# Encoder layer with neighbourhood attention, gated delta recurrence and gated feed-forward

A Trainium2 kernel in Tile, and a series of changes to it. Each change is traced through the code, then its result is given.

The kernel projects 512 tokens of width 2048 with `col_tile`, which loads weights on the sync queue, splits them into high and low `F32R` parts and accumulates three products per block in a `pg` bank. Three loops over eight heads form the key and query Gram blocks, the attention heads and the delta-rule values, and the out-projection and a feed-forward in 11 segments follow. Work such as `kq_post`, `attend`, `recur` and `finish_head` is written as generators, which `pump` resumes one step at a time between matmuls, while `lanes` inverts the triangular systems on the Vector engine. Intermediate results pass through DRAM tiles such as `s_gram` and `s_uq`. Semaphores and slots are derived from tile accesses, and `pin` keeps the matmuls and some activations in the order of the code.

## The inputs

The reference program's inputs, by name, type and shape:

~~~text
x_prompt: float32 [1, 256, 2048]
x_sample: float32 [1, 256, 2048]
norm_mix_w: float32 [1, 2048]
w_in: float32 [1, 2048, 7200]
na_rpb: float32 [1, 8, 15, 31]
dn_conv_w: float32 [1, 5, 3072]
dn_A_log: float32 [1, 2, 8]
dn_dt_bias: float32 [1, 2, 8]
dn_norm_w: float32 [1, 128]
w_out: float32 [1, 2048, 2048]
norm_ffn_w: float32 [1, 2048]
w_gate: float32 [1, 2048, 5632]
w_up: float32 [1, 2048, 5632]
w_down: float32 [1, 5632, 2048]
final_norm_w: float32 [2048]
~~~

## The kernel

This version passes the check below.

~~~python
from contextlib import ExitStack
import concourse.bass as bass
import concourse.tile as tile
from concourse import mybir
from concourse.masks import make_identity
from concourse._compat import with_exitstack
F32 = mybir.dt.float32
F32R = mybir.dt.float32r
I32 = mybir.dt.int32
AF = mybir.ActivationFunctionType
ALU = mybir.AluOpType
AX = mybir.AxisListType
PSUM = bass.MemoryType.PSUM
DRAM = bass.MemoryType.DRAM
P = 128
T = 512
D = 2048
KT = D // P
H = 8
NB = 2
L = 256
C = 64
FF = 5632
NFF = FF // P
SEG = 4
NSEG = NFF // SEG
EPS = 1e-6
QSCALE = 128 ** -0.5
BLK = 16
AHEAD = 120
NA_GAP = 8
FIN_GAP = 6
CORE_START = 2
N_GAP = 1
NA_START = 5
LANE_WORK = 1800
def r32(ap):
    return ap.bitcast(F32)
@with_exitstack
def hybrid_encoder(ctx: ExitStack, tc: tile.TileContext, xT, w_in, w_ba, w_out, w_gate,
                   w_up, w_down, nw_mix, nw_ffn, nw_fin, na_bias, conv_w, lane_par,
                   dn_nw, lane_mask, y):
    nc = tc.nc
    act = nc.scalar.activation
    tt = nc.vector.tensor_tensor
    ts = nc.vector.tensor_scalar
    stt = nc.vector.scalar_tensor_tensor
    pin = tc.keep_in_program_order
    def mm(*a, **k):
        pin(nc.tensor.matmul(*a, **k))
    def transpose(*a):
        pin(nc.tensor.transpose(*a))
    cons = ctx.enter_context(tc.tile_pool(name="cons", bufs=1, side="left"))
    wp = ctx.enter_context(tc.tile_pool(name="wp", bufs=2, side="left"))
    xp = ctx.enter_context(tc.tile_pool(name="xp", bufs=1, side="left"))
    dp = ctx.enter_context(tc.tile_pool(name="dp", bufs=1, space=DRAM))
    pg = ctx.enter_context(tc.tile_pool(name="pg", bufs=3, space=PSUM))
    ones = cons.tile([P, P], F32, name="ones")
    nc.vector.memset(ones, 1.0)
    ones_r = cons.tile([P, 1], F32R, name="ones_r")
    nc.vector.tensor_copy(ones_r, ones[:, :1])
    ident = cons.tile([P, P], F32, name="ident")
    make_identity(nc, ident)
    epsc = cons.tile([P, 1], F32, name="epsc")
    nc.vector.memset(epsc, EPS)
    nwm = cons.tile([P, KT], F32, name="nwm")
    nc.gpsimd.dma_start(nwm, nw_mix)
    nwf = cons.tile([P, KT], F32, name="nwf")
    nc.gpsimd.dma_start(nwf, nw_ffn)
    nwl = cons.tile([P, KT], F32, name="nwl")
    nc.gpsimd.dma_start(nwl, nw_fin)
    cw = cons.tile([P, 24, 5], F32, name="cw")
    nc.gpsimd.dma_start(cw, conv_w)
    lpar = cons.tile([P, 2], F32, name="lpar")
    nc.gpsimd.dma_start(lpar, lane_par)
    dnw = cons.tile([P, 1], F32, name="dnw")
    nc.gpsimd.dma_start(dnw, dn_nw)
    s_ba = dp.tile([32, T], F32, name="s_ba")
    s_qq = dp.tile([H, T], F32, name="s_qq")
    s_kq = dp.tile([H, P, 2, T], F32, name="s_kq")
    s_gram = dp.tile([4, H * NB, C, 2, C], F32, name="s_gram")
    s_eg = dp.tile([H * NB, 2, 2, 4, C], F32, name="s_eg")
    s_uq = dp.tile([H * NB, 2, C, 4, 2, C], F32, name="s_uq")
    s_na = dp.tile([H, P, T], F32, name="s_na")
    def split(hi, lo, src, scale=None):
        if scale is None:
            act(out=hi, in_=src, func=AF.Copy)
            tt(lo, src, r32(hi), ALU.subtract)
        else:
            act(out=hi, in_=src, func=AF.Copy, scale=scale)
            stt(lo, src, scale, r32(hi), ALU.mult, ALU.subtract)
    def load_w(src, shape, into=None):
        raw = wp.tile([P] + shape, F32, tag="raw", bufs=3, name="w_raw")
        nc.sync.dma_start(raw, src)
        if into is None:
            hi = wp.tile([P] + shape, F32R, tag="hi", bufs=3, name="w_hi")
            lo = wp.tile([P] + shape, F32R, tag="lo", bufs=3, name="w_lo")
        else:
            hi, lo = into
        with tc.high_priority(offset=AHEAD):
            split(hi, lo, raw)
        return hi, lo
    def mm3(ps, wh, wl, xh, xl, start, stop):
        mm(ps, wh, xh, start=start, stop=False)
        mm(ps, wh, xl, start=False, stop=False)
        mm(ps, wl, xh, start=False, stop=stop)
    def newton_rsqrt(out, x, pool):
        a = pool.tile(list(x.shape), F32, tag="nw", bufs=2, name="nw")
        ai, oi = a.bitcast(I32), out.bitcast(I32)
        ts(ai, x.bitcast(I32), 1, None, ALU.logical_shift_right)
        ts(oi, ai, -1, 0x5f3759df, ALU.mult, ALU.add)
        for _ in range(3):
            tt(a, out, out, ALU.mult)
            stt(a, a, -0.5, x, ALU.mult, ALU.mult)
            stt(out, a, 1.5, out, ALU.add, ALU.mult)
    chains = []
    side = []
    vector_work = []
    def advance(queue):
        while queue:
            try:
                next(queue[0])
                return
            except StopIteration:
                queue.pop(0)
    def pump():
        advance(chains)
        advance(side)
    def pause(n):
        for _ in range(n):
            yield
    def half_gemm(ps, src, xs, start, stop, every=2):
        wh, wl = load_w(src, [8, P])
        for k in range(8):
            mm3(ps, wh[:, k], wl[:, k], xs[k][0], xs[k][1],
                start and k == 0, stop and k == 7)
            if k % every == every - 1:
                pump()
        advance(vector_work)
    def col_tile(src, xs):
        ps = pg.tile([P, T], F32, tag="g", name="ps_g")
        half_gemm(ps, src[0], xs[:8], True, False)
        half_gemm(ps, src[1], xs[8:], False, True)
        return ps
    def rstd_bcast(ssq_ps, out, pool):
        sd = pool.tile([P, T], F32, tag="sq", bufs=2, name="sd")
        act(out=sd, in_=ssq_ps, func=AF.Sqrt, scale=1.0 / D, bias=epsc)
        for i in range(0, T, P):
            nc.vector.reciprocal(out[:, i:i + P], sd[:, i:i + P])
    XH, XL = [], []
    xhi = [xp.tile([P, 8, T], F32R, tag=f"x{i}", name=f"xhi{i}") for i in range(2)]
    xlo = [xp.tile([P, 8, T], F32R, tag=f"x{i + 2}", name=f"xlo{i}") for i in range(2)]
    xs = [(xhi[k // 8][:, k % 8], xlo[k // 8][:, k % 8]) for k in range(KT)]
    cp_cm = tc.tile_pool(name="cp", bufs=1, side="left", reuse_waits="tile")
    cp = cp_cm.__enter__()
    wk_cm = tc.tile_pool(name="wk", bufs=1, side="left", reuse_waits="tile")
    wk = wk_cm.__enter__()
    psm = ctx.enter_context(tc.tile_pool(name="psm", bufs=3, space=PSUM))
    pso = ctx.enter_context(tc.tile_pool(name="pso", bufs=1, space=PSUM))
    def sm_tile():
        return psm.tile([P, T], F32, tag="s", name="ps_s")
    kkq = cp.tile([P, C, 2, C], F32, tag="c", name="kkq")
    rstd = wk.tile([P, T], F32, tag="rstd", name="rstd")
    ini_cm = tc.tile_pool(name="ini", bufs=1, side="right", reuse_waits="tile")
    ini = ini_cm.__enter__()
    xr = []
    ba_raw = wp.tile([P, KT, 32], F32, tag="raw", bufs=3, name="ba_raw")
    for j in range(8):
        t = ini.tile([P, 2, T], F32, tag=f"xr{j}", name="x_raw")
        nc.sync.dma_start(t, xT[j])
        xr.append(t)
        if j == 0:
            nc.sync.dma_start(ba_raw, w_ba)
    bah = wp.tile([P, KT, 32], F32R, tag="hi", bufs=3, name="ba_hi")
    bal = wp.tile([P, KT, 32], F32R, tag="lo", bufs=3, name="ba_lo")
    for j in range(8):
        for i in range(2):
            k = 2 * j + i
            split(xs[k][0], xs[k][1], xr[j][:, i], nwm[:, k:k + 1])
        if j == 0:
            split(bah, bal, ba_raw)
    def token_rstd():
        acc = ini.tile([P, T], F32, tag="acc", name="ssq_acc")
        for k in range(KT):
            sq = acc if k == 0 else ini.tile([P, T], F32, tag="sq", bufs=2, name="x_sq")
            act(out=sq, in_=xr[k // 2][:, k % 2], func=AF.Square)
            if k:
                tt(acc, acc, sq, ALU.add)
        ps = sm_tile()
        mm(ps, ones, acc, start=True, stop=True)
        rstd_bcast(ps, rstd, ini)
        ini_cm.__exit__(None, None, None)
    def evac(ps, tag, bufs=1, pool=None):
        t = (pool or wk).tile([P, T], F32, tag=tag, bufs=bufs, name="ev_" + tag)
        tt(t, ps, rstd, ALU.mult)
        return t
    ps_ba = pso.tile([P, T], F32, tag="o0", name="ps_ba")
    for k in range(KT):
        mm3(ps_ba[:32], bah[:, k], bal[:, k], xs[k][0], xs[k][1], k == 0, k == KT - 1)
    ps_k0 = col_tile(w_in[0], xs)
    ps_q0 = col_tile(w_in[1], xs)
    token_rstd()
    ba = wk.tile([32, T], F32, tag="xi", bufs=2, name="ba")
    tt(ba, ps_ba[:32], rstd[:32], ALU.mult)
    nc.gpsimd.dma_start(s_ba, ba)
    POS = ((0, 3), (1, 2))
    half = (slice(0, 64), slice(64, 128))
    def ranged(ap, pp):
        a = ap.rearrange("p (b c t) -> p b c t", b=NB, c=4)
        return a[:, :, 0:4:3] if pp == 0 else a[:, :, 1:3]
    def conv_silu(ps, ct, out):
        xi = evac(ps, "xi", 2)
        ac = wk.tile([P, T], F32, tag="cacc", bufs=1, name="cacc")
        act(out=ac, in_=xi, func=AF.Copy, scale=cw[:, ct, 2:3])
        x3 = xi.rearrange("p (b t) -> p b t", b=NB)
        a3 = ac.rearrange("p (b t) -> p b t", b=NB)
        for j in (0, 1, 3, 4):
            o = j - 2
            lo, hi = max(0, -o), L - max(0, o)
            stt(a3[:, :, lo:hi], x3[:, :, lo + o:hi + o], cw[:, ct, j:j + 1], a3[:, :, lo:hi],
                ALU.mult, ALU.add)
        o5 = out.rearrange("p (b q c t) -> p b q c t", b=NB, q=2, c=2)
        for pp in range(2):
            pin(act(out=o5[:, :, pp], in_=ranged(ac, pp), func=AF.Silu))
    na_cm = tc.tile_pool(name="na", bufs=1, side="right", reuse_waits="tile")
    na = na_cm.__enter__()
    def kq_post(h, kq, sqh, sql):
        yield from pause(16 if h == 0 else 8)
        for b in range(NB):
            yield
            ps = sm_tile()
            gv = ps[:, :4 * C].rearrange("p (q w t) -> p q w t", q=2, w=2)
            for pp in range(2):
                for hf in range(2):
                    c0 = b * L + pp * P + hf * C
                    mm(gv[half[hf], (pp, 1 - pp)[hf]], kq[:, 0, c0:c0 + C], kq[:, :, c0:c0 + C],
                       start=True, stop=True)
            gs = na.tile([P, 2, 2, C], F32, tag=("kT", "vT")[b], name="gs")
            nc.scalar.copy(gs, gv)
            for hf in range(2):
                nc.gpsimd.dma_start(
                    s_gram[2 * hf:2 * hf + 2, h * NB + b].rearrange("k s w c -> s k (w c)"),
                    gs[half[hf]].rearrange("s k w c -> s k (w c)"))
        yield
        ps = sm_tile()
        mm(ps[:1], ones_r, sqh, start=True, stop=False)
        mm(ps[:1], ones_r, sql, start=False, stop=True)
        qrow = na.tile([32, T], F32, tag="vn", name="qrow")
        q5 = ps[:1].rearrange("p (b q c t) -> p b q c t", b=NB, q=2, c=2)
        for pp in range(2):
            nc.scalar.copy(ranged(qrow[:1], pp), q5[:, :, pp])
        nc.gpsimd.dma_start(s_qq[h], qrow[:1])
        if h == H - 1:
            vector_work.append(lanes())
    ln_cm = tc.tile_pool(name="ln", bufs=1, side="right", reuse_waits="tile")
    ln = ln_cm.__enter__()
    scs = wk.tile([P, 4, 16], F32, tag="scs", name="scs")
    rqs = wk.tile([P, 2, 16], F32, tag="rqs", name="rqs")
    egl = wk.tile([P, P], F32, tag="egl", name="egl")
    def vec(nm, w=C):
        return ln.tile([P, w], F32, tag=nm, name=nm)
    gt = {}
    def gates():
        bl, al = vec("bl"), vec("al")
        for d in range(2):
            for t, src in ((bl, s_ba[d * 8:d * 8 + 8]), (al, s_ba[16 + d * 8:16 + d * 8 + 8])):
                for k in range(4):
                    p0 = d * 64 + k * 16
                    nc.gpsimd.dma_start(
                        t[p0:p0 + 16],
                        src.rearrange("h (b c t) -> (h b) c t", b=NB, c=4)[:, k])
        xa, ax, e, z, z2, sp = vec("xa"), vec("ax"), vec("e"), vec("z"), vec("z2"), vec("sp")
        ts(xa, al, lpar[:, 0:1], None, ALU.add)
        act(out=ax, in_=xa, func=AF.Abs)
        act(out=e, in_=ax, func=AF.Exp, scale=-1.0)
        ea = vec("ea", 1)
        act(out=ea, in_=lpar[:, 1:2], func=AF.Exp)
        ts(z, e, 2.0, None, ALU.add)
        nc.vector.reciprocal(z, z)
        tt(z, z, e, ALU.mult)
        tt(z2, z, z, ALU.mult)
        ts(sp, z2, 1.0 / 17, 1.0 / 15, ALU.mult, ALU.add)
        for n in (13, 11, 9, 7, 5, 3, 1):
            tt(sp, sp, z2, ALU.mult)
            ts(sp, sp, 1.0 / n, None, ALU.add)
        stt(sp, sp, 2.0, z, ALU.mult, ALU.mult)
        stt(sp, xa, 0.0, sp, ALU.max, ALU.add)
        g = vec("g")
        ts(g, sp, ea, -1.0, ALU.mult, ALU.mult)
        on = vec("on")
        nc.vector.memset(on, 1.0)
        G, NG = vec("G"), vec("NG")
        nc.vector.tensor_tensor_scan(G[half[0]], on[half[0]], g[half[0]], 0.0, ALU.mult, ALU.add)
        nc.vector.tensor_tensor_scan(G[half[1], ::-1], on[half[1]], g[half[1], ::-1], 0.0,
                                     ALU.mult, ALU.add)
        ts(NG, G, -1.0, None, ALU.mult)
        tot = vec("tot", 1)
        nc.vector.tensor_copy(tot[half[0]], G[half[0], C - 1:C])
        nc.vector.tensor_copy(tot[half[1]], G[half[1], 0:1])
        beta = vec("beta")
        act(out=beta, in_=bl, func=AF.Exp, scale=-1.0)
        ts(beta, beta, 1.0, None, ALU.add)
        nc.vector.reciprocal(beta, beta)
        kd, eg, el = vec("kd", 2 * C), vec("eg"), vec("el", 1)
        act(out=kd[:, :C], in_=G, func=AF.Exp, scale=-1.0, bias=tot)
        act(out=eg, in_=G, func=AF.Exp)
        act(out=el, in_=tot, func=AF.Exp)
        nc.vector.tensor_copy(kd[:, C:], kd[:, :C])
        dg = vec("dg", P)
        ts(dg, ident, el, None, ALU.mult)
        E = ln.tile([P, C, C], F32, tag="E", name="E")
        nc.gpsimd.memset(E, 0.0)
        gt.update(G=G, NG=NG, beta=beta, kd=kd, eg=eg, dg=dg, E=E)
    def decays(s0, s1):
        G, NG, E = gt["G"], gt["NG"], gt["E"]
        for s in range(s0, s1):
            pin(act(out=E[half[0], s, s:], in_=G[half[0], s:], func=AF.Exp,
                    bias=NG[half[0], s:s + 1]))
            pin(act(out=E[half[1], s, :s + 1], in_=G[half[1], :s + 1], func=AF.Exp,
                    bias=NG[half[1], s:s + 1]))
    def lanes():
        beta, kd, eg, dg, E = (gt[n] for n in ("beta", "kd", "eg", "dg", "E"))
        qq = vec("qq")
        for d in range(2):
            nc.gpsimd.dma_start(kkq[half[d]].rearrange("p s w c -> p (s w c)"),
                                s_gram.rearrange("k n s w c -> (k n) (s w c)"))
        for d in range(2):
            for k in range(4):
                p0 = d * 64 + k * 16
                nc.gpsimd.dma_start(
                    qq[p0:p0 + 16],
                    s_qq.rearrange("h (b c t) -> (h b) c t", b=NB, c=4)[:, k])
        yield
        def norms(src, nm):
            x, s, r = vec(nm + "x"), vec(nm + "s"), vec(nm + "r")
            ts(x, src, EPS, None, ALU.add)
            newton_rsqrt(r, x, ln)
            tt(s, x, r, ALU.mult)
            return s, r
        dgk = kkq.rearrange("p s w c -> p (s w c)")[:, 0:C * 2 * C:2 * C + 1]
        nk, rk = norms(dgk, "nk")
        yield
        nq, rq = norms(qq, "nq")
        yield
        rqd = vec("rqd", 2 * C)
        for i in range(2):
            ts(rqd[:, i * C:i * C + C], rq, QSCALE, None, ALU.mult)
        egkq = ln.tile([P, 2, C], F32, tag="egkq", name="egkq")
        tt(egkq[:, 0], eg, rk, ALU.mult)
        nc.vector.tensor_copy(egkq[:, 1], eg)
        for d in range(2):
            for k in range(4):
                pos = (0, 2, 3, 1)[k]
                p0 = d * 64 + k * 16
                nc.gpsimd.dma_start(s_eg[:, :, d, pos], egkq[p0:p0 + 16])
        Dm, ndm, rb = vec("Dm"), vec("ndm"), vec("rb")
        tt(rb, rk, beta, ALU.mult)
        tt(Dm, rk, rb, ALU.mult)
        ts(ndm, Dm, -1.0, None, ALU.mult)
        yield
        LN = {(0, 0): 0, (0, 1): 16, (0, 2): 64 + 16, (0, 3): 64,
              (1, 0): 64 + 48, (1, 1): 64 + 32, (1, 2): 32, (1, 3): 48}
        for q in range(2):
            sl = slice(q * 32, q * 32 + 32)
            tt(kkq[:, sl, 1], kkq[:, sl, 1], E[:, sl], ALU.mult)
            yield
        h0, h1 = half
        Et = E[h0].rearrange("p s c -> p c s")
        for q in range(4):
            sl = slice(q * 16, q * 16 + 16)
            n = q * 16 + 16
            tt(kkq[h0, sl, 0, :n], kkq[h0, sl, 0, :n], Et[:, sl, :n], ALU.mult)
            tt(kkq[h1, sl, 0, :n], kkq[h1, sl, 0, :n], E[h1, sl, :n], ALU.mult)
            tt(kkq[:, sl, 0, :n], kkq[:, sl, 0, :n], ndm[:, sl, None].broadcast_to([P, 16, n]),
               ALU.mult)
            yield
        ps = sm_tile()
        mm(ps[:, :P], ones, dg, start=True, stop=True)
        nc.scalar.copy(egl, ps[:, :P])
        ps = sm_tile()
        transpose(ps[:, :P], kd, ident)
        transpose(ps[:, P:2 * P], rqd, ident)
        for (hf, st), l0 in LN.items():
            nc.scalar.copy(scs[half[hf], st], ps[half[hf], l0:l0 + 16])
        for hf in range(2):
            for pp in range(2):
                l0 = P + POS[pp][hf] * 16
                nc.scalar.copy(rqs[half[hf], pp], ps[half[hf], l0:l0 + 16])
        yield
        W = ln.tile([P, C, C], F32, tag="E", name="W")
        Wf = W.rearrange("p s c -> p (s c)")
        nc.gpsimd.memset(W, 0.0)
        nc.vector.memset(Wf[half[0], 0:C * C:C + 1], 1.0)
        nc.vector.tensor_copy(Wf[half[1], 0:C * C:C + 1], Dm[half[1]])
        work = 0
        for c in range(1, C):
            for s0 in range(0, c, BLK):
                s1 = min(s0 + BLK, c)
                n, j = s1 - s0, c - s0
                pr = ln.tile([P, BLK * C], F32, tag="prod", bufs=2, name="prod")
                pv = pr[:, :n * j].rearrange("p (s j) -> p s j", j=j)
                tt(pv, W[:, s0:s1, s0:c], kkq[:, c, 0, None, s0:c].broadcast_to([P, n, j]),
                   ALU.mult)
                nc.vector.tensor_reduce(W[:, s0:s1, c], pv, AX.X, ALU.add)
                work += 2 * n * j + 200
            if work > LANE_WORK:
                work = 0
                yield
        for q in range(2):
            sl = slice(q * 32, q * 32 + 32)
            tt(kkq[h0, sl, 0], W[h0, sl], rb[h0, sl, None].broadcast_to([64, 32, C]), ALU.mult)
            yield
            tt(kkq[h1, sl, 0], W[h1, :, sl].rearrange("p s c -> p c s"),
               nk[h1, sl, None].broadcast_to([64, 32, C]), ALU.mult)
            yield
        for (hf, st), l0 in LN.items():
            nc.gpsimd.dma_start(
                s_uq[:, hf, :, st].rearrange("n s w c -> n s (w c)"),
                kkq[l0:l0 + 16].rearrange("p s w c -> p s (w c)"))
    for h in range(H):
        kq = wk.tile([P, 2, T], F32, tag="kq", bufs=2, name="kq")
        ps = ps_k0 if h == 0 else col_tile(w_in[2 * h], xs)
        conv_silu(ps, 8 + h, kq[:, 0])
        ps = ps_q0 if h == 0 else col_tile(w_in[2 * h + 1], xs)
        conv_silu(ps, h, kq[:, 1])
        sq = na.tile([P, T], F32, tag="qT", name="q_sq")
        pin(act(out=sq, in_=kq[:, 1], func=AF.Square))
        sqh = na.tile([P, T], F32R, tag="s0", name="sqh")
        sql = na.tile([P, T], F32R, tag="s1", name="sql")
        split(sqh, sql, sq)
        if h == 0:
            gates()
        if h >= 2:
            decays((h - 2) * 11, min(C, (h - 2) * 11 + 11))
        nc.gpsimd.dma_start(s_kq[h], kq)
        chains.append(kq_post(h, kq, sqh, sql))
    def attend(h, qT, kT, vT):
        bias = na.tile([P, 2, L], F32, tag="bias", bufs=2, name="bias")
        nc.gpsimd.dma_start(bias, na_bias[h])
        yield from pause(NA_START)
        pv = sm_tile()
        for i in range(4):
            transpose(pv[:, i * P:i * P + P], vT[:, i * P:i * P + P], ident)
        vn = na.tile([P, 4, P], F32, tag="vn", name="vn")
        nc.scalar.copy(vn, pv.rearrange("p (i d) -> p i d", i=4))
        sc = []
        for b in range(NB):
            yield
            ps = sm_tile()
            for qi in range(2):
                mm(ps[:, qi * L:qi * L + L], qT[:, b * L + qi * P:b * L + qi * P + P],
                   kT[:, b * L:b * L + L], start=True, stop=True)
            s = na.tile([P, 2, L], F32, tag=f"s{b}", name="na_s")
            sc.append(s)
            tt(s, ps.rearrange("p (q k) -> p q k", q=2), bias, ALU.add)
            mx = na.tile([P, 2], F32, tag="mx", bufs=2, name="mx")
            nc.vector.tensor_reduce(mx, s, AX.X, ALU.max, negate=True)
            sm = na.tile([P, 2], F32, tag="sm", bufs=2, name="sm")
            for qi in range(2):
                act(out=s[:, qi], in_=s[:, qi], func=AF.Exp, bias=mx[:, qi:qi + 1],
                    accum_out=sm[:, qi:qi + 1])
            nc.vector.reciprocal(sm, sm)
            for qi in range(2):
                act(out=s[:, qi], in_=s[:, qi], func=AF.Copy, scale=sm[:, qi:qi + 1])
        yield from pause(NA_GAP)
        for b in range(NB):
            yield
            pt = sm_tile()
            for kt in range(2):
                for qi in range(2):
                    transpose(pt[:, kt * L + qi * P:kt * L + qi * P + P],
                              sc[b][:, qi, kt * P:kt * P + P], ident)
            pT = na.tile([P, 2, L], F32, tag="pT", name="pT")
            nc.scalar.copy(pT, pt.rearrange("p (q k) -> p q k", q=2))
            yield from pause(4)
            if b == 0:
                no = na.tile([P, T], F32, tag="s0", name="na_o")
            po = sm_tile()
            for kt in range(2):
                mm(po[:, :L], vn[:, b * 2 + kt], pT[:, kt], start=(kt == 0), stop=(kt == 1))
            nc.scalar.copy(no[:, b * L:b * L + L], po[:, :L])
        nc.gpsimd.dma_start(s_na[h], no)
    for h in range(H):
        ps = col_tile(w_in[16 + 3 * h], xs)
        qT = na.tile([P, T], F32, tag="qT", name="qT")
        stt(qT, ps, QSCALE, rstd, ALU.mult, ALU.mult)
        ps = col_tile(w_in[16 + 3 * h + 1], xs)
        kT = evac(ps, "kT", 1, na)
        ps = col_tile(w_in[16 + 3 * h + 2], xs)
        vT = evac(ps, "vT", 1, na)
        chains.append(attend(h, qT, kT, vT))
    dr_cm = tc.tile_pool(name="dr", bufs=1, side="right", reuse_waits="tile")
    state = {}
    waiting = []
    def open_recurrence():
        if state or vector_work:
            return
        ln_cm.__exit__(None, None, None)
        dr = dr_cm.__enter__()
        UQ = []
        for i in range(4):
            u = dr.tile([P, 4, 2, P], F32, tag=f"uq{i}", name=f"uq{i}")
            nc.gpsimd.memset(u, 0.0)
            UQ.append(u)
        state.update(dr=dr, UQ=UQ,
                     dmix=cp.tile([P, 2, H, T], F32R, tag="c", name="dmix"))
    prepared, traced, finished = {}, set(), set()
    def prepare(h, vT):
        dr, UQ = state["dr"], state["UQ"]
        while h > 1 and h - 2 not in traced:
            yield
        uq = UQ[2 * (h % 2):2 * (h % 2) + 2]
        kq = wk.tile([P, 2, T], F32, tag="kq", bufs=2, name="kq2")
        nc.sync.dma_start(kq, s_kq[h])
        for b in range(NB):
            for hf in range(2):
                (nc.gpsimd if h < 8 else nc.sync).dma_start(
                    uq[b][half[hf], :, :, hf * C:hf * C + C].rearrange("s i w c -> s (i w) c"),
                    s_uq[h * NB + b, hf].rearrange("s i w c -> s (i w) c"))
        yield
        pv = sm_tile()
        for i in range(4):
            transpose(pv[:, i * P:i * P + P], vT[:, i * P:i * P + P], ident)
        vn = na.tile([P, NB, 2, P], F32, tag=("vT", "s1")[h % 2], name="dvn")
        nc.scalar.copy(vn, pv.rearrange("p (b q d) -> p b q d", b=NB, q=2))
        yield from pause(2)
        pk = sm_tile()
        for i in range(4):
            transpose(pk[:, i * P:i * P + P], kq[:, 0, i * P:i * P + P], ident)
        kd = dr.tile([P, 3, NB, P], F32, tag="kd", bufs=2, name="kd")
        pk4 = pk.rearrange("p (b q d) -> p b q d", b=NB, q=2)
        for st in range(3):
            pp = 0 if st in (0, 3) else 1
            tt(kd[:, st], pk4[:, :, pp],
               scs[:, st, h * NB:h * NB + NB, None].broadcast_to([P, NB, P]), ALU.mult)
        prepared[h] = (uq, kq, vn, kd)
        yield
    def recur(h, zs):
        dr, dmix = state["dr"], state["dmix"]
        while h not in prepared:
            yield
        yield from pause(CORE_START)
        uq, kq, vn, kd = prepared[h]
        qg = dr.tile([P, NB, 2, 2, L], F32, tag="qg", name="qg")
        nc.sync.dma_start(qg.rearrange("p b w d t -> p (b w d t)"),
                            s_eg[h * NB:h * NB + NB].rearrange("b w d c t -> (b w d c t)")[None, :]
                            .broadcast_to([P, 4 * T]))
        os_ = na.tile([P, 2, NB, P], F32, tag="bias", bufs=2, name="os")
        O = [pso.tile([P, NB, P], F32, tag=f"o{i}", name=f"ps_o{i}") for i in range(2)]
        S = None
        for st in range(4):
            pp = 0 if st in (0, 3) else 1
            dirs = (0, 1) if st < 2 else (1, 0)
            if S is None:
                rv = vn[:, :, pp]
            else:
                yield
                pks = sm_tile()
                pks3 = pks.rearrange("p (w b e) -> p w b e", w=2, b=NB)[:, 0]
                for hf in range(2):
                    for b in range(NB):
                        c0 = pp * P + hf * C
                        mm(pks3[half[hf], b], qg[:, b, 0, dirs[hf], c0:c0 + C], S[:, dirs[hf], b],
                           start=True, stop=True)
                rv = dr.tile([P, NB, P], F32, tag="r", bufs=1, name="r")
                tt(rv, vn[:, :, pp], pks3, ALU.subtract)
                for hf in range(2):
                    for b in range(NB):
                        c0 = pp * P + hf * C
                        mm(O[pp][half[hf], b], qg[:, b, 1, dirs[hf], c0:c0 + C], S[:, dirs[hf], b],
                           start=(st == 1 and b == 0), stop=False, skip_group_check=True)
                yield
            pn = sm_tile()
            pn3 = pn.rearrange("p (w b e) -> p w b e", w=2, b=NB)[:, 0]
            for b in range(NB):
                mm(pn3[:, b], uq[b][:, st, 0], rv[:, b], start=True, stop=True)
            n = dr.tile([P, NB, P], F32, tag="n", bufs=1, name="n")
            nc.scalar.copy(n, pn3)
            if st == 0:
                for w in range(2):
                    tt(qg[:, :, w], qg[:, :, w],
                       kq[:, w].rearrange("p (b t) -> p b t", b=NB)[:, :, None, :]
                       .broadcast_to([P, NB, 2, L]), ALU.mult)
            yield from pause(N_GAP)
            if st < 3:
                pS = [None, None]
                for hf in range(2):
                    pS[dirs[hf]] = sm_tile()[:, :2 * P].rearrange("p (b e) -> p b e", b=NB)
                for b in range(NB):
                    for hf in range(2):
                        mm(pS[dirs[hf]][:, b], kd[half[hf], st, b], n[half[hf], b],
                           start=True, stop=True)
                Sn = dr.tile([P, 2, NB, P], F32, tag="S", bufs=2, name="S")
                if S is None:
                    for d in range(2):
                        nc.scalar.copy(Sn[:, d], pS[d])
                else:
                    for d in range(2):
                        ch = st if d == 0 else 3 - st
                        for b in range(NB):
                            lane = d * 64 + ch * 16 + h * NB + b
                            stt(Sn[:, d, b], S[:, d, b], egl[:, lane:lane + 1], pS[d][:, b],
                                ALU.mult, ALU.add)
                S = Sn
            for b in range(NB):
                mm(O[pp][:, b], uq[b][:, st, 1], n[:, b], start=(st == 0 and b == 0),
                   stop=(st > 1), skip_group_check=True)
            if st == 2:
                nc.scalar.copy(os_[:, 1], O[1])
        nc.scalar.copy(os_[:, 0], O[0])
        traced.add(h)
        side.append(finish_head(h, zs, os_))
    def finish_head(h, zs, os_):
        dr, dmix = state["dr"], state["dmix"]
        ssq = dr.tile([P, 2, NB], F32, tag="ssq", bufs=2, name="ssq")
        yo = na.tile([P, T], F32, tag="pT", name="yo")
        for pp in (1, 0):
            for b in range(NB):
                act(out=yo[:, :P], in_=os_[:, pp, b], func=AF.Square,
                    scale=rqs[:, pp, h * NB + b:h * NB + b + 1], accum_out=ssq[:, pp, b:b + 1])
        yield
        rs = dr.tile([P, 2, NB], F32, tag="rs", bufs=2, name="rs_o")
        ts(ssq, ssq, 1.0 / P, EPS, ALU.mult, ALU.add)
        newton_rsqrt(rs, ssq, dr)
        tt(ssq, rs, rqs[:, :, h * NB:h * NB + NB], ALU.mult)
        for pp in (1, 0):
            tt(os_[:, pp], os_[:, pp], ssq[:, pp, :, None].broadcast_to([P, NB, P]), ALU.mult)
        yield from pause(FIN_GAP)
        po = sm_tile()
        po4 = po.rearrange("p (b q t) -> p b q t", b=NB, q=2)
        for pp in range(2):
            for b in range(NB):
                transpose(po4[:, b, pp], os_[:, pp, b], ident)
        for pp in range(2):
            tt(ranged(yo, pp), po4[:, :, pp].rearrange("p b (c t) -> p b c t", c=2),
               ranged(zs, pp), ALU.mult)
        split(dmix[:, 0, h], dmix[:, 1, h], yo, dnw)
        finished.add(h)
    def start_waiting():
        open_recurrence()
        while state and waiting:
            h, vT, zs = waiting.pop(0)
            side.append(prepare(h, vT))
            chains.append(recur(h, zs))
    slots = (("qT", "vn"), ("kT", "s0"))
    for h in range(H):
        if h == 1:
            while vector_work:
                advance(vector_work)
            start_waiting()
        while h > 1 and h - 2 not in prepared:
            pump()
        ps = col_tile(w_in[40 + 2 * h], xs)
        vT = na.tile([P, T], F32, tag=slots[h % 2][0], name="dvT")
        conv_silu(ps, 16 + h, vT)
        start_waiting()
        ps = col_tile(w_in[40 + 2 * h + 1], xs)
        while h > 1 and h - 2 not in finished:
            pump()
        zs = evac(ps, slots[h % 2][1], 1, na)
        act(out=zs, in_=zs, func=AF.Silu)
        waiting.append((h, vT, zs))
        start_waiting()
    while vector_work:
        for _ in vector_work.pop(0):
            pass
    start_waiting()
    nmh = xp.tile([P, 8, T], F32R, tag="x0", name="nmh")
    nml = xp.tile([P, 8, T], F32R, tag="x2", name="nml")
    hT = [xp.tile([P, 8, T], F32, tag=f"x{2 * i + 1}", name=f"hT{i}") for i in range(2)]
    for h in range(H):
        no = wk.tile([P, T], F32, tag="xi", bufs=2, name="na_r")
        nc.sync.dma_start(no, s_na[h])
        split(nmh[:, h], nml[:, h], no)
    for j in range(8):
        nc.sync.dma_start(hT[j // 4][:, (2 * j) % 8:(2 * j) % 8 + 2], xT[j])
    nas = [(nmh[:, k], nml[:, k]) for k in range(8)]
    dmix = state["dmix"]
    dns = [(dmix[:, 0, k], dmix[:, 1, k]) for k in range(8)]
    def hrow(i):
        return hT[i // 8][:, i % 8]
    for i in range(KT):
        ps = pg.tile([P, T], F32, tag="g", name="ps_g")
        half_gemm(ps, w_out[i, 0], nas, True, True, 1)
        tt(hrow(i), hrow(i), ps, ALU.add)
    while chains or side:
        pump()
    dr_cm.__exit__(None, None, None)
    na_cm.__exit__(None, None, None)
    wk_cm.__exit__(None, None, None)
    hp = ctx.enter_context(tc.tile_pool(name="hp", bufs=1, side="right", reuse_waits="tile"))
    hwh = hp.tile([P, KT, T], F32R, tag="hwh", name="hwh")
    hwl = hp.tile([P, KT, T], F32R, tag="hwl", name="hwl")
    rstd2 = hp.tile([P, T], F32, tag="rstd2", name="rstd2")
    f1_cm = tc.tile_pool(name="f1", bufs=1, side="left", reuse_waits="tile")
    f1 = f1_cm.__enter__()
    acc = f1.tile([P, T], F32, tag="acc", name="ssq_acc2")
    for i in range(KT):
        ps = pg.tile([P, T], F32, tag="g", name="ps_g")
        half_gemm(ps, w_out[i, 1], dns, True, True)
        hk = hrow(i)
        tt(hk, hk, ps, ALU.add)
        split(hwh[:, i], hwl[:, i], hk, nwf[:, i:i + 1])
        sq = acc if i == 0 else f1.tile([P, T], F32, tag="sq", bufs=2, name="h_sq")
        act(out=sq, in_=hk, func=AF.Square)
        if i:
            tt(acc, acc, sq, ALU.add)
    hs = [(hwh[:, k], hwl[:, k]) for k in range(KT)]
    first = col_tile(w_gate[0], hs)
    ps = sm_tile()
    mm(ps, ones, acc, start=True, stop=True)
    rstd_bcast(ps, rstd2, f1)
    f1_cm.__exit__(None, None, None)
    cp_cm.__exit__(None, None, None)
    fp = ctx.enter_context(tc.tile_pool(name="fp", bufs=2, side="left", reuse_waits="tile"))
    def down(s, aseg, t0=0, t1=T, keep=None):
        for j in range(8):
            if keep is None:
                wh, wl = load_w(w_down[s, j], [2, SEG, P])
            else:
                wh, wl = keep[0][:, j], keep[1][:, j]
                if t0 == 0:
                    load_w(w_down[s, j], [2, SEG, P], (wh, wl))
            for i in range(2):
                ps = pg.tile([P, T], F32, tag="g", name="ps_g")
                for k in range(SEG):
                    mm3(ps[:, t0:t1], wh[:, i, k], wl[:, i, k], aseg[:, 0, k, t0:t1],
                        aseg[:, 1, k, t0:t1], k == 0, k == SEG - 1)
                hk = hrow(2 * j + i)[:, t0:t1]
                tt(hk, hk, ps[:, t0:t1], ALU.add)
                yield 2 * j + i
    def final_norm(b, acc):
        t0, t1 = b * L, b * L + L
        yield from pause(2)
        ps = sm_tile()
        for i in range(2):
            mm(ps[:, i:i + 1], acc[:, i * P:i * P + P], ones[:, :1], start=True, stop=True)
        sd = fp.tile([P, 2], F32, tag="sd", name="sd3")
        act(out=sd, in_=ps[:, :2], func=AF.Sqrt, scale=1.0 / D, bias=epsc)
        nc.vector.reciprocal(sd, sd)
        dgs = fp.tile([P, 2, P], F32, tag="dgs", name="dgs")
        for i in range(2):
            ts(dgs[:, i], ident, sd[:, i:i + 1], None, ALU.mult)
        yield from pause(3 if b == 0 else 0)
        rs = sm_tile()[:, :L]
        mm(rs, ones, dgs.rearrange("p i t -> p (i t)"), start=True, stop=True)
        for k in range(KT):
            hk = hrow(k)[:, t0:t1]
            stt(hk, hk, nwl[:, k:k + 1], rs, ALU.mult, ALU.mult)
            if k % 4 == 3:
                i = k // 8
                nc.sync.dma_start(y[b, k // 4], hT[i][:, k % 8 - 3:k % 8 + 1, t0:t1])
                yield
    def finish(s, aseg, b, keep):
        t0, t1 = b * L, b * L + L
        acc = fp.tile([P, L], F32, tag="acc", name="ssq_acc3")
        for n in down(s, aseg, t0, t1, keep):
            hk = hrow(n)[:, t0:t1]
            sq = acc if n == 0 else fp.tile([P, L], F32, tag="fsq", name="f_sq")
            act(out=sq, in_=hk, func=AF.Square)
            if n:
                tt(acc, acc, sq, ALU.add)
            pump()
        chains.append(final_norm(b, acc))
    prev = None
    for s in range(NSEG):
        aseg = xp.tile([P, 2, SEG, T], F32R, tag=f"x{2 * (s % 2)}", name="aseg")
        for k in range(SEG):
            f = s * SEG + k
            pgt = first if f == 0 else col_tile(w_gate[f], hs)
            ga = fp.tile([P, T], F32, tag="ga", name="ga")
            tt(ga, pgt, rstd2, ALU.mult)
            act(out=ga, in_=ga, func=AF.Silu)
            put = col_tile(w_up[f], hs)
            up = fp.tile([P, T], F32, tag="up", name="up")
            tt(up, put, rstd2, ALU.mult)
            tt(up, up, ga, ALU.mult)
            split(aseg[:, 0, k], aseg[:, 1, k], up)
        if prev is not None:
            for _ in down(*prev):
                pass
        prev = (s, aseg)
    keep = [hp.tile([P, 8, 2, SEG, P], F32R, tag=t, name="wd_" + t) for t in ("hwh", "hwl")]
    for b in range(NB):
        finish(*prev, b, keep)
    while chains:
        pump()
def _layout(i):
    import numpy as np
    import ml_dtypes
    f = {k: np.asarray(v) for k, v in i.items()}
    out = {}
    x = np.concatenate([f["x_prompt"].reshape(L, D), f["x_sample"].reshape(L, D)], 0)
    out["xT"] = x.T.reshape(8, 2, P, T).transpose(0, 2, 1, 3)
    def tiles(w):
        k, n = w.shape
        return w.reshape(2, 8, P, n // P, P).transpose(3, 0, 2, 1, 4)
    w_in = f["w_in"][0]
    nt = tiles(w_in[:, :7168])
    order = []
    for h in range(H):
        order += [24 + 8 + h, 24 + h]
    for h in range(H):
        order += [h, 8 + h, 16 + h]
    for h in range(H):
        order += [24 + 16 + h, 48 + h]
    out["w_in"] = nt[order]
    out["w_ba"] = w_in[:, 7168:].reshape(KT, P, 32).transpose(1, 0, 2)
    out["w_out"] = tiles(f["w_out"][0])
    out["w_gate"] = tiles(f["w_gate"][0])
    out["w_up"] = tiles(f["w_up"][0])
    out["w_down"] = f["w_down"][0].reshape(NSEG, SEG, P, 8, 2, P).transpose(0, 3, 2, 4, 1, 5)
    for nm, src in (("nw_mix", f["norm_mix_w"][0]), ("nw_ffn", f["norm_ffn_w"][0]),
                    ("nw_fin", f["final_norm_w"])):
        out[nm] = src.reshape(KT, P).T
    t = np.arange(L)
    r, c = t // C, t % C
    cs = np.clip(c - 8, 0, C - 16)
    dr = r[None, :] - r[:, None] + 7
    dc = c[None, :] - c[:, None] + 15
    inside = (c[None, :] >= cs[:, None]) & (c[None, :] < cs[:, None] + 16)
    bias = np.where(inside[None], f["na_rpb"][0][:, dr, np.clip(dc, 0, 30)], np.float32(-1e30))
    out["na_bias"] = bias.reshape(H, 2, P, L).transpose(0, 2, 1, 3)
    out["conv_w"] = f["dn_conv_w"][0].reshape(5, 24, P).transpose(2, 1, 0)
    par = np.stack([f["dn_dt_bias"][0], f["dn_A_log"][0]], -1)
    out["lane_par"] = np.broadcast_to(par[:, None, :, None, :], (2, 4, H, NB, 2)).reshape(P, 2)
    out["dn_nw"] = f["dn_norm_w"][0].reshape(P, 1)
    up = np.triu(np.ones((C, C), np.float32))
    out["lane_mask"] = np.concatenate([np.broadcast_to(up, (64, C, C)),
                                       np.broadcast_to(up.T, (64, C, C))], 0).astype(ml_dtypes.bfloat16)
    return {k: np.ascontiguousarray(v) for k, v in out.items()}
_NAMES = ["xT", "w_in", "w_ba", "w_out", "w_gate", "w_up", "w_down", "nw_mix", "nw_ffn", "nw_fin",
          "na_bias", "conv_w", "lane_par", "dn_nw", "lane_mask"]
def kernel(**inputs):
    import numpy as _np
    import concourse.bacc as _bacc
    import concourse.tile as _tile
    from concourse import mybir as _mybir
    from concourse.bass_utils import run_bass_kernel_spmd as _run
    nc = _bacc.Bacc("TRN2", target_bir_lowering=False, num_devices=1)
    lay = _layout(inputs)
    arrays, args = {}, []
    for name in _NAMES:
        a = lay[name]
        arrays[f"in_{name}_dram"] = a
        args.append(nc.dram_tensor(f"in_{name}_dram", a.shape, _mybir.dt.from_np(a.dtype), kind="ExternalInput").ap())
    out = nc.dram_tensor("out_0_dram", (NB, 4, P, 4, L), _mybir.dt.float32, kind="ExternalOutput").ap()
    with _tile.TileContext(nc) as tc:
        hybrid_encoder(tc, *args, out)
    r = _run(nc, [arrays], core_ids=[0])
    got = _np.asarray(r.results[0]["out_0_dram"]).reshape(NB, 4, P, 4, L)
    got = got.transpose(0, 4, 1, 3, 2).reshape(NB, 1, L, D)
    return _np.ascontiguousarray(got[0]), _np.ascontiguousarray(got[1])
~~~

## The check

Each version is built for the chip and then run in the instruction-level simulator with its race detector on. The run must end, and the outputs must be finite and agree with the reference within bounds. A version can fail by a data race (a PSUM bank conflict among them), a semaphore race, a deadlock, NaN or inf, wrong values, a read of memory that it has not written, or a refusal by the build. The simulator fills memory that was never written with NaN and refuses most reads of bytes that still belong to an earlier tile. Tile gives a tile its slot at its first write; tiles of one tag take their slots in the order in which the code first writes them, while other ready work may be reordered; a deadlock over slots is found when the kernel is built.

## Change 1, to the kernel above

~~~diff
--- before.py
+++ after.py
@@ -57,8 +57,6 @@
     pg = ctx.enter_context(tc.tile_pool(name="pg", bufs=3, space=PSUM))
     ones = cons.tile([P, P], F32, name="ones")
     nc.vector.memset(ones, 1.0)
-    ones_r = cons.tile([P, 1], F32R, name="ones_r")
-    nc.vector.tensor_copy(ones_r, ones[:, :1])
     ident = cons.tile([P, P], F32, name="ident")
     make_identity(nc, ident)
     epsc = cons.tile([P, 1], F32, name="epsc")
@@ -204,7 +202,6 @@
     tt(ba, ps_ba[:32], rstd[:32], ALU.mult)
     nc.gpsimd.dma_start(s_ba, ba)
     POS = ((0, 3), (1, 2))
-    half = (slice(0, 64), slice(64, 128))
     def ranged(ap, pp):
         a = ap.rearrange("p (b c t) -> p b c t", b=NB, c=4)
         return a[:, :, 0:4:3] if pp == 0 else a[:, :, 1:3]
@@ -224,27 +221,26 @@
             pin(act(out=o5[:, :, pp], in_=ranged(ac, pp), func=AF.Silu))
     na_cm = tc.tile_pool(name="na", bufs=1, side="right", reuse_waits="tile")
     na = na_cm.__enter__()
-    def kq_post(h, kq, sqh, sql):
+    def kq_post(h, kq, sq):
         yield from pause(16 if h == 0 else 8)
         for b in range(NB):
             yield
             ps = sm_tile()
-            gv = ps[:, :4 * C].rearrange("p (q w t) -> p q w t", q=2, w=2)
+            gv = ps.rearrange("p (q w c t) -> p q w c t", q=2, w=2, c=2)
             for pp in range(2):
-                for hf in range(2):
-                    c0 = b * L + pp * P + hf * C
-                    mm(gv[half[hf], (pp, 1 - pp)[hf]], kq[:, 0, c0:c0 + C], kq[:, :, c0:c0 + C],
-                       start=True, stop=True)
+                c0 = b * L + pp * P
+                mm(gv[:, pp], kq[:, 0, c0:c0 + P], kq[:, :, c0:c0 + P], start=True, stop=True)
             gs = na.tile([P, 2, 2, C], F32, tag=("kT", "vT")[b], name="gs")
-            nc.scalar.copy(gs, gv)
             for hf in range(2):
+                sl = slice(hf * C, hf * C + C)
+                src = gv[sl, :, :, hf]
+                nc.scalar.copy(gs[sl], src if hf == 0 else src[:, ::-1])
                 nc.gpsimd.dma_start(
                     s_gram[2 * hf:2 * hf + 2, h * NB + b].rearrange("k s w c -> s k (w c)"),
-                    gs[half[hf]].rearrange("s k w c -> s k (w c)"))
+                    gs[sl].rearrange("s k w c -> s k (w c)"))
         yield
         ps = sm_tile()
-        mm(ps[:1], ones_r, sqh, start=True, stop=False)
-        mm(ps[:1], ones_r, sql, start=False, stop=True)
+        mm(ps[:1], ones[:, :1], sq, start=True, stop=True)
         qrow = na.tile([32, T], F32, tag="vn", name="qrow")
         q5 = ps[:1].rearrange("p (b q c t) -> p b q c t", b=NB, q=2, c=2)
         for pp in range(2):
@@ -257,6 +253,7 @@
     scs = wk.tile([P, 4, 16], F32, tag="scs", name="scs")
     rqs = wk.tile([P, 2, 16], F32, tag="rqs", name="rqs")
     egl = wk.tile([P, P], F32, tag="egl", name="egl")
+    half = (slice(0, 64), slice(64, 128))
     def vec(nm, w=C):
         return ln.tile([P, w], F32, tag=nm, name=nm)
     gt = {}
@@ -425,15 +422,12 @@
         conv_silu(ps, h, kq[:, 1])
         sq = na.tile([P, T], F32, tag="qT", name="q_sq")
         pin(act(out=sq, in_=kq[:, 1], func=AF.Square))
-        sqh = na.tile([P, T], F32R, tag="s0", name="sqh")
-        sql = na.tile([P, T], F32R, tag="s1", name="sql")
-        split(sqh, sql, sq)
         if h == 0:
             gates()
-        if h >= 2:
-            decays((h - 2) * 11, min(C, (h - 2) * 11 + 11))
+        if h >= 2 and (h - 2) * 16 < C:
+            decays((h - 2) * 16, (h - 2) * 16 + 16)
         nc.gpsimd.dma_start(s_kq[h], kq)
-        chains.append(kq_post(h, kq, sqh, sql))
+        chains.append(kq_post(h, kq, sq))
     def attend(h, qT, kT, vT):
         bias = na.tile([P, 2, L], F32, tag="bias", bufs=2, name="bias")
         nc.gpsimd.dma_start(bias, na_bias[h])
@@ -586,8 +580,7 @@
                 pS = [None, None]
                 for hf in range(2):
                     pS[dirs[hf]] = sm_tile()[:, :2 * P].rearrange("p (b e) -> p b e", b=NB)
-                for b in range(NB):
-                    for hf in range(2):
+                    for b in range(NB):
                         mm(pS[dirs[hf]][:, b], kd[half[hf], st, b], n[half[hf], b],
                            start=True, stop=True)
                 Sn = dr.tile([P, 2, NB, P], F32, tag="S", bufs=2, name="S")
~~~

The change builds the Gram blocks in `kq_post` from one matmul with 128 stationary columns per `pp`, feeds `sq` unsplit to the row sum, runs `decays` in steps of 16, and reorders the `pS` matmuls. Two things are to be checked: whether each half of `gs` receives its own diagonal blocks in the order `s_gram` expects, and whether the single `qT` slot can serve each `sq` until its delayed read.

Each matmul fills `gv[:, pp]`, 2 × 2 × 64 = 256 columns, from 256 columns of `kq[:, :, c0:c0 + P]`. Partitions 0–63 hold the pair's first chunk, 64–127 its second, so `gv[sl, :, :, hf]` is the diagonal block of half `hf`. `ranged` puts chunks 0 and 3 in `pp` 0, 1 and 2 in `pp` 1. The lower half copies 0, 1; the upper has 3, 2, which `src[:, ::-1]` turns into the 2, 3 of `s_gram`.

Head 0's row sum runs at the twentieth resumption, after 16 pauses and three yields. Head 1's `Square` follows 16 pumps, so it waits for a matmul four pumps later. The matmuls between are head 0's Gram products and head 2's first half tile. None reads head 1's `sq`, so the wait ends. Later heads read at the twelfth resumption: head 1 at pump 15 of the 16 before head 2's `Square`, head 7 four pumps after `qT` asks for the slot, with other `pg` slots for that `col_tile`.

`decays` covers 4 × 16 = 64 rows. The reordered `pS` products each start and stop on their own columns, so no sum is lost.

Verdict: it passes the check.

Result: the version passed the check.

## Change 2, on top of change 1

~~~diff
--- before.py
+++ after.py
@@ -57,6 +57,8 @@
     pg = ctx.enter_context(tc.tile_pool(name="pg", bufs=3, space=PSUM))
     ones = cons.tile([P, P], F32, name="ones")
     nc.vector.memset(ones, 1.0)
+    ones_r = cons.tile([P, 1], F32R, name="ones_r")
+    nc.vector.tensor_copy(ones_r, ones[:, :1])
     ident = cons.tile([P, P], F32, name="ident")
     make_identity(nc, ident)
     epsc = cons.tile([P, 1], F32, name="epsc")
@@ -202,6 +204,7 @@
     tt(ba, ps_ba[:32], rstd[:32], ALU.mult)
     nc.gpsimd.dma_start(s_ba, ba)
     POS = ((0, 3), (1, 2))
+    half = (slice(0, 64), slice(64, 128))
     def ranged(ap, pp):
         a = ap.rearrange("p (b c t) -> p b c t", b=NB, c=4)
         return a[:, :, 0:4:3] if pp == 0 else a[:, :, 1:3]
@@ -221,7 +224,7 @@
             pin(act(out=o5[:, :, pp], in_=ranged(ac, pp), func=AF.Silu))
     na_cm = tc.tile_pool(name="na", bufs=1, side="right", reuse_waits="tile")
     na = na_cm.__enter__()
-    def kq_post(h, kq, sq):
+    def kq_post(h, kq, sqh, sql):
         yield from pause(16 if h == 0 else 8)
         for b in range(NB):
             yield
@@ -253,7 +256,6 @@
     scs = wk.tile([P, 4, 16], F32, tag="scs", name="scs")
     rqs = wk.tile([P, 2, 16], F32, tag="rqs", name="rqs")
     egl = wk.tile([P, P], F32, tag="egl", name="egl")
-    half = (slice(0, 64), slice(64, 128))
     def vec(nm, w=C):
         return ln.tile([P, w], F32, tag=nm, name=nm)
     gt = {}
@@ -422,12 +424,15 @@
         conv_silu(ps, h, kq[:, 1])
         sq = na.tile([P, T], F32, tag="qT", name="q_sq")
         pin(act(out=sq, in_=kq[:, 1], func=AF.Square))
+        sqh = na.tile([P, T], F32R, tag="s0", name="sqh")
+        sql = na.tile([P, T], F32R, tag="s1", name="sql")
+        split(sqh, sql, sq)
         if h == 0:
             gates()
-        if h >= 2 and (h - 2) * 16 < C:
-            decays((h - 2) * 16, (h - 2) * 16 + 16)
+        if h >= 2:
+            decays((h - 2) * 11, min(C, (h - 2) * 11 + 11))
         nc.gpsimd.dma_start(s_kq[h], kq)
-        chains.append(kq_post(h, kq, sq))
+        chains.append(kq_post(h, kq, sqh, sql))
     def attend(h, qT, kT, vT):
         bias = na.tile([P, 2, L], F32, tag="bias", bufs=2, name="bias")
         nc.gpsimd.dma_start(bias, na_bias[h])
@@ -580,7 +585,8 @@
                 pS = [None, None]
                 for hf in range(2):
                     pS[dirs[hf]] = sm_tile()[:, :2 * P].rearrange("p (b e) -> p b e", b=NB)
-                    for b in range(NB):
+                for b in range(NB):
+                    for hf in range(2):
                         mm(pS[dirs[hf]][:, b], kd[half[hf], st, b], n[half[hf], b],
                            start=True, stop=True)
                 Sn = dr.tile([P, 2, NB, P], F32, tag="S", bufs=2, name="S")
~~~

The change restores `ones_r`, the split into `sqh` and `sql`, the eleven-row `decays`, the early `half` and the `pS` order, and gives `kq_post` the parameters `sqh, sql`. Two things are to be checked: whether the row-sum matmul in `kq_post` reads the squares of its own head when the generator resumes, and whether tags `qT`, `s0` and `s1` free their slots without a deadlock.

The signature names `sqh, sql`, but the body still calls `mm(ps[:1], ones[:, :1], sq, start=True, stop=True)`, so `sq` is the variable of `hybrid_encoder`, looked up at resumption. Heads 1 to 7 reach that line at their twelfth resumption, before `sq` is bound again. Head 0 reaches it at its twentieth, four pumps after head 1 bound `sq`, so `s_qq[0]` receives head 1's sums. They pass through `qq`, `rq` and `rqd` into `rqs` and nowhere else. `finish_head` scales the rows by `rqs` and divides by a root mean square taken with the same `rqs`. A wrong positive factor therefore cancels except beside `EPS`, 1e-6, and matters only where head 0's scaled mean square is near that.

Head 0's `sq` is read only by `split`, which frees `qT` for head 1. Head 1's is read at pumps 4 and 15 of the 16 before head 2's `Square`. Head 7's is read four pumps after the attention `qT` asks for the slot, by a matmul that does not need `qT`. `sqh` is read only inside `split` and `sql` by nothing, so `s0` and `s1` free at once and no circle of waits forms.

Verdict: it passes the check.

Result: the version passed the check.

## Change 3, to the kernel above

~~~diff
--- before.py
+++ after.py
@@ -229,7 +229,7 @@
         for b in range(NB):
             yield
             ps = sm_tile()
-            gv = ps[:, :4 * C].rearrange("p (q w t) -> p q w t", q=2, w=2)
+            gv = ps.rearrange("p (q w t) -> p q w t", q=2, w=2)
             for pp in range(2):
                 for hf in range(2):
                     c0 = b * L + pp * P + hf * C
@@ -430,8 +430,8 @@
         split(sqh, sql, sq)
         if h == 0:
             gates()
-        if h >= 2:
-            decays((h - 2) * 11, min(C, (h - 2) * 11 + 11))
+        if h >= 2 and (h - 2) * 16 < C:
+            decays((h - 2) * 16, (h - 2) * 16 + 16)
         nc.gpsimd.dma_start(s_kq[h], kq)
         chains.append(kq_post(h, kq, sqh, sql))
     def attend(h, qT, kT, vT):
~~~

The change makes `gv` in `kq_post` a view of the whole of `ps` instead of its first `4 * C` columns, and runs `decays` in steps of 16 for four heads. Two things are to be checked: whether `gv` matches the shapes of the matmul operands and of `gs`, and whether the `decays` calls fill every row of `E` before `lanes` reads it.

`ps` has `T` = 512 columns. Divided as `q=2, w=2`, the whole tile gives `t` = 128, so `gv[half[hf], (pp, 1 - pp)[hf]]` spans 2 × 128 = 256 columns. The moving operand `kq[:, :, c0:c0 + C]` has 2 × 64 = 128. The page "TensorE: Matmul & The Clock Gate" of the Trainium skill gives a matmul as `lhsT.T @ rhs`, so its output has exactly the columns of the moving operand, and these two do not agree.

The first such call comes when head 0's generator has spent 16 pauses and one yield. That is its eighteenth resumption, on the second `pump` of head 2's first `col_tile`, with `b`, `pp` and `hf` all 0. `nc.scalar.copy(gs, gv)` is a second fault, since `gs` ends in `C` = 64 against 128, but it stands after the four matmuls and is not reached.

The `decays` calls for `h` 2 to 5 would fill rows 0–16, 16–32, 32–48 and 48–64, all of `E`. The first of them stands behind head 2's two `col_tile` calls, so the build stops at the matmul before it.

Verdict: the build refuses it.

Result: the version was refused by the build.

~~~text
AssertionError: matmul output free dimension mismatch: expected 128 (rhs free dimension), but got 256
  line 127, in pump: advance(chains)
  line 122, in advance: next(queue[0])
  line 236, in kq_post: mm(gv[half[hf], (pp, 1 - pp)[hf]], kq[:, 0, c0:c0 + C], kq[:, :, c0:c0 + C],
  line 50, in mm: pin(nc.tensor.matmul(*a, **k))
~~~

## Change 4, to the kernel above

~~~diff
--- before.py
+++ after.py
@@ -586,8 +586,7 @@
                 pS = [None, None]
                 for hf in range(2):
                     pS[dirs[hf]] = sm_tile()[:, :2 * P].rearrange("p (b e) -> p b e", b=NB)
-                for b in range(NB):
-                    for hf in range(2):
+                    for b in range(NB):
                         mm(pS[dirs[hf]][:, b], kd[half[hf], st, b], n[half[hf], b],
                            start=True, stop=True)
                 Sn = dr.tile([P, 2, NB, P], F32, tag="S", bufs=2, name="S")
~~~

The change moves the state-update matmuls of `recur` inside the `hf` loop, so that both `b` blocks of one `pS` tile are written before the other tile is allocated. Two things are to be checked: whether each `start=True` matmul leaves the other `b` block of its bank intact, and whether the `psm` slots can still be granted in the new order of first writes.

Block `b` of a `pS` tile is columns 128`b` to 128`b` + 127 of one bank, and every product carries `start=True, stop=True`. The page "PSUM — Partial Sum Buffer" of the Trainium skill says that such a first matmul clears written bits over the bank but leaves the data. No later matmul accumulates onto either block, so block 0 keeps its sums while block 1 is written. `half[hf]` selects one half of the array rows and `dirs[hf]` one tile, so each bank still receives products from a single row half.

`psm` has three slots. The tile of `hf` 0 is first written, then that of `hf` 1, and the only instruction now between them is the second product of `hf` 0. It reads `kd` and `n` and asks for no slot. `pn` is emptied by `nc.scalar.copy(n, pn3)`, which every `pS` product needs first, so its slot returns without either state tile. Each state tile is read by copies or `stt` that touch only its own `d`, with no `yield` before them. The two grants therefore wait on nothing that waits on them.

Verdict: it passes the check.

Result: the version passed the check.

## Change 5, to the kernel above

~~~diff
--- before.py
+++ after.py
@@ -543,8 +543,8 @@
         uq, kq, vn, kd = prepared[h]
         qg = dr.tile([P, NB, 2, 2, L], F32, tag="qg", name="qg")
         nc.sync.dma_start(qg.rearrange("p b w d t -> p (b w d t)"),
-                            s_eg[h * NB:h * NB + NB].rearrange("b w d c t -> (b w d c t)")[None, :]
-                            .broadcast_to([P, 4 * T]))
+                          s_eg[h * NB:h * NB + NB].rearrange("b w d c t -> (b w d c t)")[None, :]
+                          .broadcast_to([P, 4 * T]))
         os_ = na.tile([P, 2, NB, P], F32, tag="bias", bufs=2, name="os")
         O = [pso.tile([P, NB, P], F32, tag=f"o{i}", name=f"ps_o{i}") for i in range(2)]
         S = None
@@ -668,10 +668,10 @@
     nmh = xp.tile([P, 8, T], F32R, tag="x0", name="nmh")
     nml = xp.tile([P, 8, T], F32R, tag="x2", name="nml")
     hT = [xp.tile([P, 8, T], F32, tag=f"x{2 * i + 1}", name=f"hT{i}") for i in range(2)]
+    for h in range(0, H, 2):
+        nc.sync.dma_start(r32(nml[:, h:h + 2]), s_na[h:h + 2].rearrange("h p t -> p h t"))
     for h in range(H):
-        no = wk.tile([P, T], F32, tag="xi", bufs=2, name="na_r")
-        nc.sync.dma_start(no, s_na[h])
-        split(nmh[:, h], nml[:, h], no)
+        split(nmh[:, h], nml[:, h], r32(nml[:, h]))
     for j in range(8):
         nc.sync.dma_start(hT[j // 4][:, (2 * j) % 8:(2 * j) % 8 + 2], xT[j])
     nas = [(nmh[:, k], nml[:, k]) for k in range(8)]
@@ -746,10 +746,11 @@
         mm(rs, ones, dgs.rearrange("p i t -> p (i t)"), start=True, stop=True)
         for k in range(KT):
             hk = hrow(k)[:, t0:t1]
-            stt(hk, hk, nwl[:, k:k + 1], rs, ALU.mult, ALU.mult)
-            if k % 4 == 3:
+            tt(hk, hk, rs, ALU.mult)
+            if k % 2:
                 i = k // 8
-                nc.sync.dma_start(y[b, k // 4], hT[i][:, k % 8 - 3:k % 8 + 1, t0:t1])
+                nc.sync.dma_start(y[b, k // 4, :, k % 4 - 1:k % 4 + 1],
+                                  hT[i][:, k % 8 - 1:k % 8 + 1, t0:t1])
                 yield
     def finish(s, aseg, b, keep):
         t0, t1 = b * L, b * L + L
~~~

The change loads `s_na` in pairs straight into `nml` and splits it in place, and in `final_norm` multiplies by `rs` with `tt` instead of `stt`, storing `y` in row pairs. Two things are to be checked: whether the in-place `split` reads each row of `nml` before overwriting it, and whether each row stored to `y` carries every factor of the final norm.

Four loads, each of two heads, fill the eight rows of `nml`. In `split`, the activation reads the row and writes `hi`, then `tt(lo, src, r32(hi), ALU.subtract)` writes the same row. That subtraction needs `hi`, so the copy has already read the row. Within it, `lo` and `src` coincide element for element. The page "VectorE: DVE Perf Modes" of the Trainium skill gives an fp32 two-tensor operation one element per cycle, with no mode that sends one tensor through both ports, so each element is read before it is replaced. The first place holds.

In `final_norm`, `rs` is `ones` times `dgs`, the reciprocal root mean square of each token on every partition. `tt(hk, hk, rs, ALU.mult)` leaves the hidden value times `rs`. `nwl` is loaded from `nw_fin`, but no line reads it any more, and `_layout` puts `final_norm_w` into no other array. For each `b`, the stores at `k` = 1, 3, ..., 15 cover all 16 rows, each without `nwl[:, k:k + 1]`. Every element of both outputs lacks its channel's weight.

Verdict: it gives wrong values.

Result: the version gave wrong values.

~~~text
output 0 (1, 256, 2048): relative error 8.711e-01 (under 2e-2 is asked for); farthest at (0, 118, 941): 5.0232133865356445 for 39.13397979736328
output 1 (1, 256, 2048): relative error 8.711e-01 (under 2e-2 is asked for); farthest at (0, 69, 1987): -4.4612717628479 for -36.40235137939453
~~~
